# A change to a kernel

A Trainium2 kernel in Tile. Each change is traced through the code before it is run; then its result is given, and at the end why.

## The inputs

From the reference program:

~~~python
D_MODEL = 1024
BATCH = 1
SEQ = 2048
DEPTH = 2
N_A_LAYERS = DEPTH // 2
N_B_LAYERS = DEPTH - N_A_LAYERS
EPS = 1e-6
CHUNK = 128
A_WIDTH = 2 * D_MODEL
A_GROUP_WIDTH = 256
A_GROUPS = A_WIDTH // A_GROUP_WIDTH
HEAD_DIM = 128
DILATED_GROUPS = ((128, 1), (512, 4), (2048, 16))
N_GROUPS = len(DILATED_GROUPS)
Q_HEADS_PER_GROUP = D_MODEL // HEAD_DIM
KV_HEADS_PER_GROUP = 2
Q_PER_KV = Q_HEADS_PER_GROUP // KV_HEADS_PER_GROUP
N_Q_HEADS = N_GROUPS * Q_HEADS_PER_GROUP
N_KV_HEADS = N_GROUPS * KV_HEADS_PER_GROUP
B_WIDTH = Q_HEADS_PER_GROUP * HEAD_DIM
BAND = 128
kernel_name = "yoco_gmlp_dilated_hybrid"
_drawn_inputs = setup_inputs
def setup_inputs(seed: int = 0) -> dict:
    key = jax.random.key(seed)
    ks = jax.random.split(key, 24)
    nrm = lambda k, shape, sc: jax.random.normal(k, shape, jnp.float32) * sc
    D = D_MODEL
    return {
        "x": nrm(ks[0], (BATCH, SEQ, D), 1.0),
        "c": nrm(ks[1], (BATCH, D), 1.0),
        "a_ada_w": nrm(ks[2], (N_A_LAYERS, D, 3 * D), 0.5 * D ** -0.5),
        "a_ada_b": nrm(ks[3], (N_A_LAYERS, 3 * D), 0.01),
        "a_norm_g": 1.0 + nrm(ks[4], (N_A_LAYERS, D), 0.05),
        "a_w_in": nrm(ks[5], (N_A_LAYERS, D, 3 * A_WIDTH), D ** -0.5),
        "a_sgu_g": 1.0 + nrm(ks[6], (N_A_LAYERS, A_WIDTH), 0.05),
        "a_w_spatial": nrm(ks[7], (N_A_LAYERS, A_GROUPS, CHUNK, CHUNK), 0.5 * CHUNK ** -0.5),
        "a_b_spatial": 1.0 + nrm(ks[8], (N_A_LAYERS, A_GROUPS, CHUNK), 0.01),
        "a_w_out": nrm(ks[9], (N_A_LAYERS, A_WIDTH, D), A_WIDTH ** -0.5),
        "kv_ada_w": nrm(ks[10], (D, 2 * D), 0.5 * D ** -0.5),
        "kv_ada_b": nrm(ks[11], (2 * D,), 0.01),
        "kv_norm_g": 1.0 + nrm(ks[12], (D,), 0.05),
        "w_kv": nrm(ks[13], (D, 2 * N_KV_HEADS * HEAD_DIM), D ** -0.5),
        "k_norm_g": 1.0 + nrm(ks[14], (HEAD_DIM,), 0.05),
        "b_ada_w": nrm(ks[15], (N_B_LAYERS, D, 3 * D), 0.5 * D ** -0.5),
        "b_ada_b": nrm(ks[16], (N_B_LAYERS, 3 * D), 0.01),
        "b_norm_g": 1.0 + nrm(ks[17], (N_B_LAYERS, D), 0.05),
        "b_w_in": nrm(ks[18], (N_B_LAYERS, D, N_Q_HEADS * HEAD_DIM + B_WIDTH), D ** -0.5),
        "b_q_norm_g": 1.0 + nrm(ks[19], (N_B_LAYERS, HEAD_DIM), 0.05),
        "b_w_out": nrm(ks[20], (N_B_LAYERS, B_WIDTH, D), B_WIDTH ** -0.5),
    }
def setup_inputs(seed=0):
    import zlib
    import numpy as np
    out = dict(_drawn_inputs(seed))
    spreads = {}
    factors = {'a_ada_b': 8.0,
     'a_norm_g': 5.043,
     'a_sgu_g': 8.0,
     'a_b_spatial': 8.0,
     'kv_ada_b': 8.0,
     'kv_norm_g': 8.0,
     'k_norm_g': 8.0,
     'b_ada_b': 8.0,
     'b_norm_g': 8.0,
     'b_q_norm_g': 8.0}
    for name, (base, spread) in spreads.items():
        noise = np.random.default_rng([zlib.crc32(name.encode()), seed]).standard_normal(out[name].shape)
        drawn = base * np.exp(spread * noise) if base else spread * noise
        out[name] = __import__('jax').numpy.asarray(drawn.astype(out[name].dtype))
    for name, factor in factors.items():
        out[name] = (out[name] * factor).astype(out[name].dtype)
    return out
~~~

## The kernel

This version passes the check below. Parts that the changes do not touch are left out, as marked.

~~~python
from contextlib import ExitStack
import numpy as np
import concourse.bacc as bacc
import concourse.bass as bass
import concourse.tile as tile
from concourse import mybir
from concourse.bass_utils import run_bass_kernel_spmd
from concourse.masks import make_identity
from concourse._compat import with_exitstack
F32 = mybir.dt.float32
F32R = mybir.dt.float32r
AF = mybir.ActivationFunctionType
ALU = mybir.AluOpType
AX = mybir.AxisListType
P = 128
D = 1024
S = 2048
AW = 2048
NQ = 4
TPQ = 4
QT = TPQ * P
NT = S // P
KT = D // P
EPS = 1e-6
NH = 24
DIL = (1, 4, 16)
BIG = 1.0e30
@with_exitstack
def trunk(ctx, tc, out, x, c, a_ada_w, a_ada_b, a_norm_g, a_w_in, a_sgu_g, a_w_spatial,
          a_b_spatial, a_w_out, kv_ada_w, kv_ada_b, kv_norm_g, w_kv, k_norm_g, b_ada_w,
          b_ada_b, b_norm_g, b_w_in, b_q_norm_g, b_w_out, dbg=None):
    nc = tc.nc
    x = x[0]
    out = out[0]
    a_w_in = a_w_in[0]
    a_w_out = a_w_out[0]
    b_w_in = b_w_in[0]
    b_w_out = b_w_out[0]
    cp = ctx.enter_context(tc.tile_pool(name="cp", bufs=1))
    big = ctx.enter_context(tc.tile_pool(name="big", bufs=6))
    wp = ctx.enter_context(tc.tile_pool(name="wp", bufs=8))
    rp = ctx.enter_context(tc.tile_pool(name="rp", bufs=6))
    xp = ctx.enter_context(tc.tile_pool(name="xp", bufs=4))
    ep = ctx.enter_context(tc.tile_pool(name="ep", bufs=6))
    bp = ctx.enter_context(tc.tile_pool(name="bp", bufs=2))
    sp = ctx.enter_context(tc.tile_pool(name="sp", bufs=4))
    tp = ctx.enter_context(tc.tile_pool(name="tp", bufs=8))
    ap_ = ctx.enter_context(tc.tile_pool(name="ap", bufs=2))
    ps = ctx.enter_context(tc.tile_pool(name="ps", bufs=4, space=bass.MemoryType.PSUM))
    dp = ctx.enter_context(tc.tile_pool(name="dp", bufs=1, space=bass.MemoryType.DRAM))
    x1d = dp.tile([S, D], F32, name="x1d")
    kvd = dp.tile([S, 3, 512], F32, name="kvd")
    qd = [dp.tile([S, 2, 520], F32, name=f"qd{g}") for g in range(3)]
    od = [dp.tile([S, D], F32, name=f"od{g}") for g in range(3)]
    std = [dp.tile([S, 16], F32, name=f"std{g}") for g in range(3)]
    zd = dp.tile([S, D], F32, name="zd")
# ... lines 57 to 63 stand in the diff
        for _ in range(n):
            if not fillers:
                return
            g = fillers.pop(0)
            try:
                next(g)
                fillers.append(g)
            except StopIteration:
                pass
    rate = [0, 0]
    def tick(part=1.0):
        rate[1] += rate[0] * part
        n = int(rate[1])
        rate[1] -= n
        fill(n)
    def drain():
        while fillers:
            fill(1)
    def evt(name, dt=F32):
        return ep.tile([P, 512], dt, tag="ev", name=name)
    def pst(name, tag="a"):
        return ps.tile([P, 512], F32, tag=tag, name=name)
    ident = cp.tile([P, P], F32, name="ident")
    make_identity(nc, ident)
    ones = cp.tile([P, 1], F32, name="ones")
    nc.vector.memset(ones, 1.0)
    mhalf = cp.tile([P, 16], F32, name="mhalf")
    nc.vector.memset(mhalf, -0.5)
    def columns(rows, nm):
        vec = evt(f"vec{nm}")
        nc.vector.memset(vec[:, 0:P], 0.0)
        off, o = [], 0
        for r in rows:
            n = r.shape[0] // P
            nc.sync.dma_start(vec[o:o + n, 0:P], r.rearrange("(k p) -> k p", p=P))
            off.append(o)
            o += n
        pv = pst(f"pv{nm}")
        nc.tensor.transpose(pv[:, 0:P], vec[:, 0:P], ident)
        t = cp.tile([P, o], F32, name=f"cols{nm}")
        nc.vector.tensor_copy(t, pv[:, 0:o])
        return [t[:, i:i + r.shape[0] // P] for i, r in zip(off, rows)]
    def load_x(t):
        xt = xp.tile([P, D], F32, tag="xin", name=f"x_{t}")
        nc.sync.dma_start(xt, x[t * P:(t + 1) * P, :])
        return xt
    xts = [load_x(0)]
    c_c, ang_c, aab_c = columns([c[0], a_norm_g[0], a_ada_b[0, 0:2 * D]], "a")
    sc = cp.tile([P, KT], F32, name="sc")
    nc.scalar.activation(sc, c_c, AF.Silu)
    xts += [load_x(t) for t in range(1, TPQ)]
    late = {}
    def late_constants():
        kg, bg, kb, bb, sgu, kn, qn = columns(
            [kv_norm_g, b_norm_g[0], kv_ada_b, b_ada_b[0, 0:2 * D], a_sgu_g[0], k_norm_g,
             b_q_norm_g[0]], "b")
        late.update(kg=kg, bg=bg, kb=kb, bb=bb, sgu=sgu)
        gqk = cp.tile([P, 1], F32, name="gqk")
        nc.vector.tensor_scalar(gqk, kn, qn, float(P) ** -0.5, ALU.mult, ALU.mult)
        b_s = cp.tile([P, 8, P], F32, name="b_s")
        nc.sync.dma_start(b_s, a_b_spatial.rearrange("o g t -> o (g t)").broadcast_to([P, 8 * P])
                          .rearrange("p (g t) -> p g t", g=8))
        late.update(gqk=gqk, b_s=b_s)
    dist = cp.tile([P, 256], F32, name="dist")
    nc.gpsimd.iota(dist, pattern=[[1, 256]], base=-P, channel_multiplier=-1,
                   allow_small_or_imprecise_dtypes=True)
    nc.gpsimd.affine_select(dist, dist, pattern=[[-1, 256]], compare_op=ALU.is_ge,
                            fill=-BIG, base=P, channel_multiplier=1)
    nc.gpsimd.affine_select(dist, dist, pattern=[[1, 256]], compare_op=ALU.is_ge,
                            fill=-BIG, base=0, channel_multiplier=-1)
    slopes = cp.tile([P, NH], F32, name="slopes")
    for h in range(NH):
        nc.gpsimd.memset(slopes[:, h:h + 1], 2.0 ** (-8.0 * (h + 1) / NH) * DIL[h // 8])
    upto = cp.tile([P, P], F32, name="upto")
    nc.gpsimd.memset(upto, 1.0)
    nc.gpsimd.affine_select(upto, upto, pattern=[[1, P]], compare_op=ALU.is_ge, fill=0.0, base=0,
                            channel_multiplier=-1)
    def ada_acc(res, w, c0, nm):
        acc = evt(f"acc_{nm}")
        for k in range(KT):
# ... lines 144 to 159 left out
    def delayed(gen):
        for _ in gen:
            for job in later:
                job[0] -= 1
            while later and later[0][0] <= 0:
                later.pop(0)[1]()
            yield
        while later:
            yield
            later.pop(0)[1]()
    def ada_col(dst, w, c0, bo, nm):
        for h in range(2):
            res = []
            yield from ada_acc(res, w, c0 + h * 512, f"{nm}{h}")
# ... lines 174 to 178 left out
    def ada_affine(dst, w, bo, go, nm):
        yield from ada_col(dst[1], w, 0, bo[:, 0:KT], nm + "sh")
        yield from ada_col(dst[0], w, D, bo[:, KT:2 * KT], nm + "sc")
        later.append([2, lambda: nc.vector.scalar_tensor_tensor(dst[0], dst[0], 1.0, go, ALU.add, ALU.mult)])
    def ada_gate(w, b, i, nm):
        for h in range(2):
            res = []
            cs = slice(h * 512, (h + 1) * 512)
            yield from ada_acc(res, w, 2 * D + h * 512, f"{nm}{h}")
# ... lines 188 to 192 left out
            nc.sync.dma_start(gd[i:i + 1, cs], row)
# ... lines 194 to 202 left out
    def split(hi, lo, src):
        nc.scalar.activation(hi, src, AF.Copy)
        nc.vector.tensor_tensor(lo, src, hi.bitcast(F32), ALU.subtract)
    def wunits(w, k0, n0, nm, nk=KT, ordered=False):
        us = []
        for kk in range(nk):
            u = wp.tile([P, 2, 512], F32R, tag="w", name=f"w_{nm}{kk}")
            raw = rp.tile([P, 512], F32, tag="raw", name=f"raw_{nm}{kk}")
            ld = nc.sync.dma_start(raw, w[(k0 + kk) * P:(k0 + kk + 1) * P, n0:n0 + 512])
            last_ld[0] = ld
            if ordered:
                tc.keep_in_program_order(ld)
            split(u[:, 0, :], u[:, 1, :], raw)
            us.append(u)
        return us
    last_mm, last_ld = [None], [None]
    stores = []
    def store_late(n):
        for s in stores:
            s[0] += 1
        with tc.issue_after(last_ld[0].ins):
            while stores and stores[0][0] >= n:
# ... lines 225 to 228 left out
    def dense(hs, w, n0, nm, evac, early=None, ready=None):
        pts = {}
        for kh, (hh, hl) in enumerate(hs):
            us = wunits(w, kh * KT, n0, f"{nm}_{kh}_") if ready is None else ready
            if len(us) < KT:
                us = us + wunits(w, len(us), n0, f"{nm}_{kh}b_", KT - len(us))
            for pr in range(2):
# ... lines 236 to 238 left out
                for k in range(KT):
                    for t in (2 * pr, 2 * pr + 1):
                        sl = slice(t * P, (t + 1) * P)
                        mm3(pts[t], hh[:, k, sl], hl[:, k, sl], us[k],
# ... lines 243 to 248 left out
                    for t in (2 * pr, 2 * pr + 1):
                        evac(t, pts[t])
    def dense_f(hh, hl, w, n0, nm, evac):
        pts = [pst(f"pd_{nm}_{i}", "d") for i in range(2)]
        for kk in range(0, KT, 4):
            for j in range(0, 4, 2):
                u = wp.tile([P, 2, 2, 256], F32R, tag="w", name=f"w_{nm}{kk + j}")
                raw = rp.tile([P, 2, 256], F32, tag="raw", name=f"raw_{nm}{kk + j}")
                nc.sync.dma_start(
                    raw, w[(kk + j) * P:(kk + j + 2) * P, n0:n0 + 256].rearrange("(k p) n -> p k n", p=P))
                split(u[:, 0], u[:, 1], raw)
                for k in (kk + j, kk + j + 1):
                    for i in range(2):
                        wh = u[:, 0, k % 2, i * P:(i + 1) * P]
                        wl = u[:, 1, k % 2, i * P:(i + 1) * P]
                        nc.tensor.matmul(pts[i], wh, hh[:, k, :], start=k == 0, stop=False)
                        nc.tensor.matmul(pts[i], wh, hl[:, k, :], start=False, stop=False)
                        nc.tensor.matmul(pts[i], wl, hh[:, k, :], start=False, stop=k == KT - 1)
                    tick(0.25)
        for i in range(2):
            evac(i, pts[i])
    def block_of(b):
        return (b_w_in, b * D) if b < 4 else (a_w_in, AW + (b - 4) * D)
    def combine_weights(blocks, where):
        todo = [(b, k) for b in blocks for k in range(4)]
        quads = {}
        def load(i):
            b, k = todo[i]
            w, n0 = block_of(b)
            q = quads[i] = []
            for r in range(2):
                if where == "sums" or where == "both" and i % 2:
                    t = [sum_tile(f"cw{b}{k}{r}{c}")[:, 0:512] for c in range(2)]
                    for c in range(2):
                        nc.sync.dma_start(t[c], w[(4 * r + k) * P:(4 * r + k + 1) * P,
                                                  n0 + c * 512:n0 + (c + 1) * 512])
                else:
                    t = xp.tile([P, 2, 512], F32, tag="xin", name=f"cw{b}{k}{r}")
                    nc.sync.dma_start(t, w[(4 * r + k) * P:(4 * r + k + 1) * P, n0:n0 + D]
                                      .rearrange("p (c n) -> p c n", c=2))
                    t = [t[:, c, :] for c in range(2)]
                q += t
        def combine(i):
            t1, t3, t4, t2 = quads[i]
            e = nc.vector if where == "sums" else nc.gpsimd
            e.tensor_tensor(t1, t3, t1, ALU.subtract)
            e.tensor_tensor(t3, t2, t3, ALU.subtract)
            e.tensor_tensor(t2, t2, t1, ALU.subtract)
            e.tensor_tensor(t4, t4, t2, ALU.subtract)
        def store(i):
            b, k = todo[i]
            t1, t3, t4, t2 = quads.pop(i)
            for j, t in enumerate((t1, t2, t3, t4)):
                nc.sync.dma_start(wt[b][j][k * P:(k + 1) * P, :], t)
            if k == 3:
                combined.add(b)
        for i in range(len(todo) + 2):
            if 0 <= i - 2:
                store(i - 2)
            yield
            if i < len(todo):
                with tc.issue_after(last_ld[0].ins):
                    load(i)
            yield
            if 0 <= i - 1 < len(todo):
                combine(i - 1)
            yield
    combined = set()
    flip = [False]
    jobs, wo = [], {}
    def presplit():
        us, raws = {}, {}
        for i in range(2 * KT + 2):
            if i >= 2:
                nc.sync.dma_start(wod[(i - 2) // KT, (i - 2) % KT], us.pop(i - 2).bitcast(F32))
            if i < 2 * KT:
                n, kk = divmod(i, KT)
                raws[i] = rp.tile([P, 512], F32, tag="raw", name=f"rawo{n}{kk}")
                nc.sync.dma_start(raws[i], b_w_out[kk * P:(kk + 1) * P, n * 512:(n + 1) * 512])
            if 1 <= i <= 2 * KT:
# ... lines 329 to 334 stand in the diff
                q = []
                for r in range(2):
                    t = wp.tile([P, 2, 512], F32, tag="w", name=f"co{h}{k}{r}")
                    nc.sync.dma_start(t, a_w_out[(8 * h + 4 * r + k) * P:(8 * h + 4 * r + k + 1) * P, :]
                                      .rearrange("p (c n) -> p c n", c=2))
                    q += [t[:, c, :] for c in range(2)]
# ... lines 341 to 354 stand in the diff
    def y_op(Q, n):
        return big.tile([P, 2, 2, 4, 256], F32R, tag="big", name=f"yo{Q}{n}")
    def y_sums(f):
        nc.vector.tensor_tensor(f["21"], f["21"], f["22"], ALU.add)
        nc.vector.tensor_tensor(f["11"], f["21"], f["11"], ALU.subtract)
# ... lines 360 to 373 stand in the diff
        def product(pts, a, w, first, then, at=None, rows=()):
            for h in range(2):
                us = nxt.pop() if nxt else weights(w, h)
                if h:
                    store_late(0)
                todo = [(k, i) for k in range(4) for i in range(2)]
                if h in rows:
                    todo.sort(key=lambda ki: ki[1])
                for n, (k, i) in enumerate(todo):
                    sl = slice(i * P, (i + 1) * P)
                    mm3(pts[i], ops[a][:, h, 0, k, sl], ops[a][:, h, 1, k, sl], us[k],
                        first and h + k == 0, h == 1 and k == 3, True)
                    if n % 2 == 0:
                        continue
                    if at and at[0] == 4 * h + n // 2:
                        with tc.issue_after(last_mm[0].ins):
                            at[1]()
                    tick(0.2857)
            nxt.append(then())
        def operand(n, src):
            ops[n] = y_op(Q, n)
            for h in range(2):
                split(ops[n][:, h, 0], ops[n][:, h, 1], fs[h][src])
        def add(o, p, q):
            for i in range(2):
                nc.vector.tensor_tensor(o[i][:, 0:512], p[i], q[i][:, 0:512], ALU.add)
        def copy(pts, t):
            for i in range(2):
                nc.scalar.activation(t[i][:, 0:512], pts[i], AF.Copy)
            return t
        product(x, "11", "11", True, lambda: weights("21", 0), rows=(1,))
        u = copy(x, [sum_tile(f"ou{Q}{i}") for i in range(2)])
        operand("s4", "12")
        product(x, "12", "21", False, lambda: weights("22", 0), rows=(0, 1))
        for i in range(2):
            evac(i, 0, x[i], None)
        operand("s2", "11")
        product(y, "s4", "22", True, lambda: weights("t2", 0))
        q = copy(y, [sum_tile(f"oq{Q}{i}") for i in range(2)])
        operand("s1", "21")
        for f in fs:
            nc.vector.tensor_tensor(f["11"], f["22"], f["11"], ALU.subtract)
        operand("s3", "11")
        product(x, "s2", "t2", True, lambda: weights("t1", 0))
        add(u, x, u)
        operand("22", "22")
        product(y, "s1", "t1", True, lambda: weights("t3", 0), rows=(1,))
        w = [rp.tile([P, 512], F32, tag="raw", name=f"ow{Q}{i}") for i in range(2)]
        add(w, y, u)
        for i in range(2):
            evac(i, 1, w[i], q[i][:, 0:512])
        product(x, "s3", "t3", True, lambda: weights("t4", 0), hook)
        for i in range(2):
            evac(2 + i, 1, x[i], w[i])
        add(u, x, u)
        product(y, "22", "t4", True, after, rows=(1,))
        for i in range(2):
            evac(2 + i, 0, y[i], u[i][:, 0:512])
        return nxt.pop()
    def load_wo(n, q):
        if q % 2 == 0:
            wo[n, q // 2] = big.tile([P, 4, 2, 512], F32R, tag="big", name=f"wo{n}{q // 2}")
        h = q % 2 * 2
        nc.sync.dma_start(wo[n, q // 2][:, h:h + 2].bitcast(F32), wod[n, 2 * q:2 * q + 2].rearrange("k p t c -> p k t c"))
    def sum_tile(nm):
        return tp.tile([P, 520], F32, tag="st", name=f"st_{nm}")
    def dense_s(ops, b, nm, evac):
        x, y = ([pst(f"pd_{nm}{c}{i}", "d") for i in range(2)] for c in "ab")
        if flip[0]:
            x, y = y, x
        flip[0] = not flip[0]
        w, n0 = block_of(b)
        src = {"11": (w, 0, n0), "21": (w, 4, n0), "22": (w, 4, n0 + 512)}
        src.update({f"t{i + 1}": (wt[b][i], 0, 0) for i in range(4)})
        def product(pts, a, w, first):
            us = wunits(*src[w], f"{nm}{w}_", 4)
            store_late(5)
            hh, hl = ops[a]
            for k in range(4):
                for i in range(2):
                    sl = slice(i * P, (i + 1) * P)
                    mm3(pts[i], hh[:, k, sl], hl[:, k, sl], us[k], first and k == 0, k == 3, True)
                tick(0.2857)
            job = jobs.pop(0) if jobs else None
            if job:
                with tc.issue_after(last_ld[0].ins):
                    job()
        def tmp(n):
            return [sum_tile(f"{nm}{n}{i}") for i in range(2)]
        def add(o, p, q):
            for i in range(2):
                nc.vector.tensor_tensor(o[i][:, 0:512], p[i], q[i][:, 0:512], ALU.add)
        product(x, "11", "11", True)
        u2 = tmp("u")
        for i in range(2):
            nc.scalar.activation(u2[i][:, 0:512], x[i], AF.Copy)
        product(y, "s2", "t2", True)
        add(u2, y, u2)
        product(x, "12", "21", False)
        for i in range(2):
            evac(i, x[i], 0)
        product(y, "s3", "t3", True)
        u3 = tmp("v")
        add(u3, y, u2)
        product(x, "s1", "t1", True)
# ... lines 479 to 481 left out
        product(y, "22", "t4", False)
# ... lines 483 to 490 left out
    def dense_s2(ops, bs, nm, evac, late):
        x, y = ([pst(f"pd_{nm}{c}{i}", "d") for i in range(2)] for c in "ab")
        def product(pts, a, b, w, first):
# ... lines 494 to 496 left out
            us = wunits(*src[w], f"{nm}{b}{w}_", 4)
            store_late(5)
            hh, hl = ops[a]
            for k in range(4):
                for i in range(2):
                    sl = slice(i * P, (i + 1) * P)
                    mm3(pts[i], hh[:, k, sl], hl[:, k, sl], us[k], first and k == 0, k == 3, True)
# ... lines 504 to 521 left out
        product(y, "22", b0, "t4", True)
# ... lines 523 to 529 left out
        product(x, "s2", b0, "t2", True)
# ... lines 531 to 535 left out
        for b in bs:
            if b == b1:
                product(x, "22", b, "t4", True)
                w[b] = copy(x, "w1")
                product(y, "s2", b, "t2", True)
# ... lines 541 to 543 left out
            product(x, "s3", b, "t3", True)
# ... lines 545 to 548 left out
            product(y, "s1", b, "t1", True)
# ... lines 550 to 589 left out
    def norm_T2(xts, pr, hk, keep, nm):
# ... lines 591 to 606 left out
        for k2, pt in zip(range(0, KT, 2), pts):
            hf = keep[pr, k2] = sum_tile(f"{nm}{k2}")[:, 0:512].rearrange("p (k t) -> p k t", k=2)
# ... lines 609 to 612 left out
    def make_ops(ops, keep, nm):
# ... lines 614 to 617 left out
        for j in (0, 2):
            js = slice(j, j + 2)
            r0, r1, h0, h1 = (keep[i, j + 4 * c] for i in range(2) for c in range(2))
# ... lines 621 to 639 left out
    def spatial_weights():
        for g in range(8):
# ... lines 642 to 646 left out
            nc.gpsimd.affine_select(wst[:, g, :], wst[:, g, :], pattern=[[1, P]],
                                    compare_op=ALU.is_ge, fill=0.0, base=0, channel_multiplier=-1)
# ... lines 649 to 672 left out
    def sums_A(Q, hA, m):
# ... lines 674 to 688 left out
        def sums():
# ... lines 690 to 693 left out
            split(*ops["s2"], s["s2"])
        return ops, [sums] + [lambda n=n: split(*ops[n], s[n]) for n in ("s3", "s1", "s4")]
# ... lines 696 to 705 left out
    def begin(aff):
# ... lines 707 to 717 left out
        def load_w(c):
            ws[c] = wp.tile([P, 2, 512], F32, tag="w", name=f"wf{c}")
# ... lines 720 to 739 left out
            s4 = pst(f"pc_a{c}")
            for h in range(2):
                for i in range(2):
                    nc.tensor.matmul(s4[:, 2 * h + i:2 * h + i + 1], accs[c][:, h, i * P:(i + 1) * P],
                                     ones, start=True, stop=True)
            k2 = slice(2 * c, 2 * c + 2)
            nc.vector.tensor_tensor(aff[1][:, k2], s4[:, 0:2], aab_c[:, 2 * c:2 * c + 2], ALU.add)
            nc.vector.tensor_tensor(aff[0][:, k2], s4[:, 2:4], aab_c[:, KT + 2 * c:KT + 2 * c + 2], ALU.add)
            last = nc.vector.scalar_tensor_tensor(aff[0][:, k2], aff[0][:, k2], 1.0,
                                                  ang_c[:, 2 * c:2 * c + 2], ALU.add, ALU.mult)
            for kk in range(2):
                for pr in range(2):
                    k = 2 * c + kk
                    act = nc.scalar.activation(hf[:, k, pr * 256:pr * 256 + 256], pcs[c][pr][:, kk, :],
                                               AF.Identity, scale=aff[0][:, k:k + 1], bias=aff[1][:, k:k + 1])
            ends[:] = [last, act]
            return last
        def high(k):
            nc.scalar.activation(hA[0][:, k, :], hf[:, k, :], AF.Copy)
        def low(k):
            nc.vector.tensor_tensor(hA[1][:, k, :], hf[:, k, :], hA[0][:, k, :].bitcast(F32), ALU.subtract)
        def product(k, t):
            return nc.tensor.matmul(pts[t], hf[:, k, t * P:(t + 1) * P], ws[k // 2][:, k % 2, :],
                                    start=k == 0, stop=k == KT - 1)
        sq = sp.tile([P, 16], F32, tag="sqa", bufs=1, name="sqa0")
        rs = []
        def squares(t):
            j = wp.tile([P, D], F32, tag="w", name=f"sqj_a{t}")
            nc.scalar.activation(j, xts[t], AF.Square, accum_out=sq[:, t:t + 1])
            rs.append(rstd_of(sq[:, t:t + 1], 1, D, f"r_a{t}"))
        def scale(t):
            return nc.vector.tensor_scalar(xts[t], xts[t], rs[t][:, 0:1], None, ALU.mult)
        load_aw(0)
        load_w(0)
        for c in range(1, 4):
            load_aw(c)
            load_w(c)
        for t in range(TPQ):
            squares(t)
        for t in range(3):
            last = scale(t)
        with tc.issue_after(last.ins):
            add(0, 0)
            add(0, 1)
        with tc.issue_after(scale(3).ins):
            for k in range(2, KT):
                last = add(0, k)
        transposes(0)
        with tc.issue_after(last.ins):
            last = affine(0)
        for c in range(4):
            more = c + 1 < 4
            if more:
                transposes(c + 1)
                with tc.issue_after(last.ins):
                    if c:
                        low(2 * c - 2)
                        low(2 * c - 1)
                    for k in range(4 if c else 0, KT):
                        last = add(c + 1, k)
                if c + 2 < 4:
                    with tc.issue_after(last.ins):
                        for k in range(4):
                            last = add(c + 2, k)
            for i, (k, t) in enumerate((k, t) for k in (2 * c, 2 * c + 1) for t in range(TPQ)):
                mm = product(k, t)
                if i == 5 and more:
                    with tc.issue_after(mm.ins), tc.issue_after(last.ins):
                        last = affine(c + 1)
            high(2 * c)
            high(2 * c + 1)
        m, sqv = v_tiles(0)
        ev = v_evac(0, m, sqv, 0)
        for t in range(TPQ):
            ev(t, pts[t])
        for k in range(4, KT):
            low(k)
        return hA, m, sqv, ends
    def layer_A(Q, hA, m, sqv, j0):
        if Q:
# ... lines 820 to 829 stand in the diff
        for j in range(j0, 0 if Q else 4):
            with ExitStack() as behind:
                if Q == 0 and j == 1:
                    for i in ends:
                        behind.enter_context(tc.issue_after(i.ins))
                dense([hA], a_w_in, AW + j * 512, f"v{Q}{j}", v_evac(Q, m, sqv, j))
        for t in range(TPQ):
            nc.vector.tensor_reduce(sqv[t][:, 15:16], sqv[t][:, 0:4], AX.X, ALU.add)
            rv = rstd_of(sqv[t][:, 15:16], 1, AW, f"rv{Q}_{t}")
            for h in range(2):
                nc.vector.tensor_scalar(m[h][:, t, :], m[h][:, t, :], rv[:, 0:1], None, ALU.mult)
        mt = [big.tile([P, KT, QT], F32, tag="big", name=f"mt{Q}_{h}") for h in range(2)]
        def mix(e):
            pm = pst(f"pm{Q}_{e}")
            for t in range(TPQ):
                nc.tensor.matmul(pm[:, t * P:(t + 1) * P], m[e // 8][:, t, (e % 8) * P:(e % 8 + 1) * P],
                                 wst[:, e // 2, :], start=True, stop=True)
            nc.vector.scalar_tensor_tensor(
                mt[e // 8][:, e % 8, :].rearrange("p (c t) -> p c t", t=P),
                pm.rearrange("p (c t) -> p c t", t=P), late["sgu"][:, e:e + 1],
                late["b_s"][:, e // 2, :].unsqueeze(1).broadcast_to([P, TPQ, P]), ALU.mult, ALU.add)
        for j in range(8):
            def ev(i, pt, j=j):
                e = 2 * j + i
                mix(e)
                u = evt(f"u{Q}_{e}")
                nc.scalar.activation(u, pt, AF.Gelu_apprx_tanh)
# ... lines 857 to 863 stand in the diff
        for j in range(8):
            if j % 4 == 0 and not fast:
                yT.append((bigr(f"yh{Q}{j}"), bigr(f"yl{Q}{j}")))
            def ev(i, pt, j=j):
                e = 2 * j + i
                z = evt(f"z{Q}_{e}")
                nc.scalar.activation(z, pt, AF.Silu)
                y = mt[e // 8][:, e % 8, :]
                nc.vector.tensor_tensor(y, y, z, ALU.mult)
                if fast:
                    o_ = yo["12" if e % 8 >= 4 else "11"]
                    split(o_[:, e // 8, 0, e % 4, :], o_[:, e // 8, 1, e % 4, :], y[:, 0:256])
                    if e % 8 == 7:
                        y_sums(fs[e // 8])
                    return
                yh, yl = yT[e // 8]
                nc.scalar.activation(yh[:, e % 8, :], y, AF.Copy)
                nc.vector.tensor_tensor(yl[:, e % 8, :], y, yh[:, e % 8, :].bitcast(F32), ALU.subtract)
            dense_f(*hA, a_w_in, 2 * AW + j * 256, f"z{Q}{j}", ev)
        aside[0] = True
# ... lines 884 to 891 stand in the diff
            nc.sync.dma_start(xt, x[(Q * TPQ + t) * P:(Q * TPQ + t + 1) * P, :])
            xts.append(xt)
        sq1 = [sp.tile([P, 16], F32, tag="sq1", name=f"sq1{Q}_{t}") for t in range(TPQ)]
        hk, hb, keep = [], {}, {}
        def operands():
            hk.extend((bigr(f"hkh{Q}"), bigr(f"hkl{Q}")))
            hb.update(new_ops(f"b{Q}"))
        def done(t, n, tmp):
            s_ = slice(n * 512, (n + 1) * 512)
            nc.vector.tensor_tensor(xts[t][:, s_], xts[t][:, s_], tmp, ALU.add)
            nc.scalar.activation(tmp, xts[t][:, s_], AF.Square, accum_out=sq1[t][:, n:n + 1])
            seen[t] += 1
            if seen[t] == 2:
                tt = Q * TPQ + t
                def store():
                    nc.sync.dma_start(x1d[tt * P:(tt + 1) * P, :], xts[t])
                if fast:
                    stores.append([0, store])
                else:
                    store()
                nc.vector.tensor_tensor(sq1[t][:, 2:3], sq1[t][:, 0:1], sq1[t][:, 1:2], ALU.add)
                r = rstd_of(sq1[t][:, 2:3], 1, D, f"r_b{tt}")
                if fast and t == 0:
                    xn = big.tile([P, TPQ, D], F32, tag="big", name=f"xn{Q}")
                    xs.extend(xn[:, i, :] for i in range(TPQ))
                nc.vector.tensor_scalar(xs[t] if fast else xts[t], xts[t], r[:, 0:1], None, ALU.mult)
        xs = []
        seen = [0] * TPQ
        ahead_kv = None
        first = lambda: norm_T2((xs or xts)[0:2], 0, hk, keep, f"b{Q}_1_")
        if fast:
            gbs = [bcast(gd[0:1, n * 512:(n + 1) * 512], f"ga{Q}{n}") for n in range(2)]
            def ev(t, n, a, b):
                tmp = evt(f"xo{Q}_{n}_{t}")
                if b is not None:
                    nc.vector.tensor_tensor(tmp, a, b, ALU.add)
                nc.vector.tensor_tensor(tmp, a if b is None else tmp, gbs[n], ALU.mult)
                done(t, n, tmp)
            ahead_kv = dense_o(Q, yo, fs, ev, (4, lambda: (operands(), first())),
                               lambda: wunits(w_kv, 0, 1024, f"kv{Q}2_0_", 4))
        else:
            operands()
        for n in range(0 if fast else 2):
            gb = bcast(gd[0:1, n * 512:(n + 1) * 512], f"ga{Q}{n}")
            def ev(t, pt, n=n, gb=gb):
                tmp = evt(f"xo{Q}_{n}_{t}")
                nc.vector.tensor_tensor(tmp, pt, gb, ALU.mult)
                done(t, n, tmp)
            dense(yT, a_w_out, n * 512, f"o{Q}{n}", ev,
                  {(1, 2): first} if n else None)
        return hk, hb, keep, lambda: (norm_T2((xs or xts)[2:4], 1, hk, keep, f"b{Q}_3_"), store_late(0)), ahead_kv
    def head_norm_store(pt, nh, nm):
        w = nh * P
        sq = evt(f"hs_{nm}")
        nc.scalar.activation(sq[:, 0:w], pt[:, 0:w], AF.Square)
        s4 = sp.tile([P, 16], F32, tag="sq", name=f"s4_{nm}")
        nc.vector.tensor_reduce(s4[:, 0:nh], sq[:, 0:w].rearrange("p (h d) -> p h d", d=P),
                                AX.X, ALU.add)
        r = rstd_of(s4[:, 0:nh], nh, P, f"hr_{nm}")
        nc.vector.tensor_tensor(sq[:, 0:w].rearrange("p (h d) -> p h d", d=P),
                                pt[:, 0:w].rearrange("p (h d) -> p h d", d=P),
                                r[:, 0:nh].unsqueeze(2).broadcast_to([P, nh, P]), ALU.mult)
        return sq
    def proj_B(Q, hk, hb, keep, rest, ahead, ready):
        def rows(t):
            return slice((Q * TPQ + t) * P, (Q * TPQ + t + 1) * P)
        def kvs(t, g0, n, part):
            return kvd[rows(t), g0:g0 + n // 2, :].rearrange(
                "p g (h two d) -> p g h two d", h=2, two=2)[:, :, :, part, :]
        def ev0(t, pt):
            kt = head_norm_store(pt, 4, f"k0{Q}_{t}").rearrange("p (g h d) -> p g h d", g=2, h=2)
            for g in range(2):
                nc.sync.dma_start(kvs(t, g, 2, 0)[:, 0], kt[:, g])
        def ev1(t, pt):
            kt = head_norm_store(pt, 2, f"k1{Q}_{t}")
            nc.scalar.activation(kt[:, 256:512], pt[:, 256:512], AF.Copy)
            kt = kt.rearrange("p (g h d) -> p g h d", g=2, h=2)
            nc.sync.dma_start(kvs(t, 2, 2, 0)[:, 0], kt[:, 0])
            nc.sync.dma_start(kvs(t, 0, 2, 1)[:, 0], kt[:, 1])
        def ev2(t, pt):
# ... lines 972 to 978 left out
        def q_block(g):
            def ev(t, src, n):
# ... lines 981 to 994 left out
                stores.append([0, lambda: nc.sync.dma_start(qd[g][rows(t), n, :], src)])
# ... lines 996 to 998 left out
        def z_block(_):
            def ev(t, src, n):
                zt = evt(f"zb{n}{Q}_{t}")
                nc.scalar.activation(zt, src[:, 0:512], AF.Silu)
                nc.sync.dma_start(zd[rows(t), n * 512:(n + 1) * 512], zt)
            dense_s(hb, 3, f"z{Q}b", ev)
        ops = make_ops(hb, keep, f"b{Q}")
        rate[0] = 1.7
        kv_block(2, {(0, 1): lambda: (rest(), fillers.insert(0, ops))}, ready)
        kv_block(1)
        for _ in ops:
# ... lines 1010 to 1012 left out
        while 2 not in combined:
            fill(1)
        q_block(2)
        if Q == NQ - 1:
            fillers.append(attend([(2, b) for b in range(16)], lead=16, skew=2))
            rate[0] = 9.2
# ... lines 1019 to 1057 left out
    def att_kv(g, b):
        prev, nk, _ = geom(g, b)
        pool, tag = (wp, "w") if aside[0] else (xp, "xin")
# ... lines 1061 to 1071 left out
        _, nk, _ = geom(g, b)
# ... lines 1073 to 1098 left out
    def att_2(u):
        g, b, kh = u["id"]
        _, nk, hp = geom(g, b)
        w = nk * P
        u["pr"] = []
        for c in range(nk):
# ... lines 1105 to 1140 left out
            if u["wrap"]:
# ... lines 1142 to 1146 left out
                nc.gpsimd.affine_select(prev, prev, pattern=[[0, hp], [1, P]], compare_op=ALU.is_gt,
                                        fill=0.0, base=0, channel_multiplier=-1)
# ... lines 1149 to 1151 left out
        _, nk, hp = geom(g, b)
# ... lines 1153 to 1183 left out
        _, nk, hp = geom(g, b)
# ... lines 1185 to 1204 left out
    def attend_local(Q, wrap=False, alt=False):
        bs = range(4 * Q, 4 * Q + 4)
        yield from attend([(1, b) for b in bs], wrap, 0, 1 + (wrap or alt), wrap or alt)
# ... lines 1208 to 1211 left out
        yield from attend([(0, b) for b in bs], wrap, 3, 1 + (wrap or alt), wrap or alt)
    def attend(blocks, wrap=False, lead=0, skew=1, alt=False):
        us = [{"id": (g, b, kh), "wrap": wrap and geom(g, b)[1] == 2, "alt": alt and kh == 1}
              for g, b in blocks for kh in range(2)]
        def load(i):
            if i < len(us):
                g, b, kh = us[i]["id"]
                if kh == 0:
                    us[i]["kv"] = us[i + 1]["kv"] = att_kv(g, b)
                us[i]["qt"] = att_q(g, b, kh)
        load(0)
        for _ in range(lead):
            yield
        for i in range(len(us) + 2 + skew):
            for k, st in ((2 + skew, att_4), (1 + skew, att_3), (1, att_2), (0, att_1)):
                if 0 <= i - k < len(us):
                    if k == 0:
                        load(i + 1)
                        if i % 2:
                            us[i]["kT"] = us[i - 1]["kT"]
                    st(us[i - k])
# ... lines 1233 to 1236 left out
    def finish():
# ... lines 1238 to 1240 left out
        def weights(t0, t1):
            ts_ = slice(t0, t1)
# ... lines 1243 to 1264 left out
        def load(t):
            pool, tag = (wp, "w") if t else (xp, "xin")
# ... lines 1267 to 1286 left out
        def first():
            yield from weights(0, NT - TPQ)
# ... lines 1289 to 1293 left out
        def last():
            yield from attend_local(NQ - 1, False, True)
            yield from weights(NT - TPQ, NT)
# ... lines 1297 to 1307 left out
        rate[0] = 2.0
# ... lines 1309 to 1311 left out
        rate[0] = 5.0
# ... lines 1313 to 1346 left out
    def rest_of_ada():
        yield from ada_gate(a_ada_w[0], a_ada_b, 0, "ga")
        yield from ada_affine(affk, kv_ada_w, late["kb"], late["kg"], "k")
        yield from ada_affine(affb, b_ada_w[0], late["bb"], late["bg"], "b")
    def side_work():
        yield from delayed(rest_of_ada())
        yield from combine_weights((2, 1, 0, 3), "both")
# ... lines 1354 to 1357 left out
    rate[0] = 2.2
    for Q in range(NQ):
        if Q > 0:
            fillers.append(attend_local(Q - 1, True))
            rate[0] = 0.0
        hk, hb, keep, rest, ahead_kv = layer_A(Q, hA, m, sqv, 1 if Q == 0 else 0)
# ... lines 1364 to 1367 left out
        def ahead(Q=Q):
            if Q + 1 < NQ:
                fillers.append(make_hA(nxt, Q + 1, affa))
                rate[0] = 0.9
# ... lines 1372 to 1375 left out
        proj_B(Q, hk, hb, keep, rest, ahead, ahead_kv)
# ... lines 1377 to 1380 left out
    for _ in nxt["fin"]:
        pass
_INS = ("x", "c", "a_ada_w", "a_ada_b", "a_norm_g", "a_w_in", "a_sgu_g", "a_w_spatial",
        "a_b_spatial", "a_w_out", "kv_ada_w", "kv_ada_b", "kv_norm_g", "w_kv", "k_norm_g",
# ... lines 1385 to 1398 left out
~~~

## The check

Each version is built for the chip and then run in the instruction-level simulator with its race detector on. The run must end, and the outputs must be finite and agree with the reference within bounds. A version can fail by a data race, a semaphore race, a deadlock, NaN or inf, wrong values, a read of memory that it has not written, or a refusal by the build. The simulator fills memory that was never written with NaN and refuses most reads of bytes that still belong to an earlier tile. Tile gives a tile its slot at its first write; tiles of one tag take their slots in the order in which the code first writes them, while other ready work may be reordered; a deadlock over slots is found when the kernel is built.

## Change 1, to the kernel above

~~~diff
--- before.py
+++ after.py
@@ -57,7 +57,7 @@
     gd = dp.tile([2, D], F32, name="gd")
     wod = dp.tile([2, KT, P, 2, 512], F32, name="wod")
     hd = dp.tile([2, P, KT, 256], F32, name="hd")
-    wtd = dp.tile([2, 4, 4, P, 2, 512], F32, name="wtd")
+    wtd = dp.tile([2, 7, 4, P, 2, 512], F32, name="wtd")
     wt = [[dp.tile([512, 512], F32, name=f"wt{b}_{i}") for i in range(4)] for b in range(6)]
     fillers = []
     def fill(n):
@@ -329,6 +329,7 @@
                 us[i - 1] = wp.tile([P, 2, 512], F32R, tag="w", name=f"wos{i - 1}")
                 split(us[i - 1][:, 0, :], us[i - 1][:, 1, :], raws.pop(i - 1))
             yield
+    made = [False]
     def combine_out():
         for h in range(2):
             for k in range(4):
@@ -341,14 +342,19 @@
                 yield
                 yield
                 t1, t3, t4, t2 = q
+                def keep(i, t):
+                    u = wp.tile([P, 2, 512], F32R, tag="w", name=f"cs{h}{k}{i}")
+                    split(u[:, 0, :], u[:, 1, :], t)
+                    yield
+                    nc.sync.dma_start(wtd[h, i, k], u.bitcast(F32))
+                for i, t in ((4, t1), (5, t4), (6, t2)):
+                    yield from keep(i, t)
                 for o, a, b in ((t1, t3, t1), (t3, t2, t3), (t2, t2, t1), (t4, t4, t2)):
                     nc.vector.tensor_tensor(o, a, b, ALU.subtract)
                 yield
                 for i, t in enumerate((t1, t2, t3, t4)):
-                    u = wp.tile([P, 2, 512], F32R, tag="w", name=f"cs{h}{k}{i}")
-                    split(u[:, 0, :], u[:, 1, :], t)
-                    yield
-                    nc.sync.dma_start(wtd[h, i, k], u.bitcast(F32))
+                    yield from keep(i, t)
+        made[0] = True
     def y_parts(mt):
         return [{"11": m[:, 0:4, 0:256], "12": m[:, 4:8, 0:256],
                  "21": m[:, 0:4, 256:512], "22": m[:, 4:8, 256:512]} for m in mt]
@@ -360,14 +366,12 @@
         nc.vector.tensor_tensor(f["12"], f["12"], f["11"], ALU.subtract)
     def dense_o(Q, ops, fs, evac, hook, after):
         x, y = ([pst(f"pd_o{Q}{c}{i}", "d") for i in range(2)] for c in "ab")
-        plain = {"11": (0, 0), "21": (4, 0), "22": (4, 512)}
+        place = {"t1": 0, "t2": 1, "t3": 2, "t4": 3, "11": 4, "21": 5, "22": 6}
         def weights(w, h):
-            if w in plain:
-                return wunits(a_w_out, 8 * h + plain[w][0], plain[w][1], f"o{Q}{w}{h}_", 4)
             us = []
             for k in range(4):
                 u = wp.tile([P, 2, 512], F32R, tag="w", name=f"w_o{Q}{w}{h}_{k}")
-                last_ld[0] = nc.sync.dma_start(u.bitcast(F32), wtd[h, int(w[1]) - 1, k])
+                last_ld[0] = nc.sync.dma_start(u.bitcast(F32), wtd[h, place[w], k])
                 us.append(u)
             return us
         nxt = []
@@ -820,10 +824,10 @@
             ops, sums = sums_A(Q, hA, m)
             ev = [v_evac(Q, m, sqv, j) for j in range(4)]
             dense_s2(ops, (4, 5), f"v{Q}", lambda b, t, src, n: ev[2 * (b - 4) + n](t, src[:, 0:512]), sums)
-            rate[0] = 4.1 if Q == 1 else 2.75 if Q == 2 else 2.3
+            rate[0] = 5.0 if Q == 1 else 2.75 if Q == 2 else 2.4
             if Q == 1:
                 fillers.append(combine_out())
-            if Q == 1:
+            if Q == 3:
                 fillers.append(ada_gate(b_ada_w[0], b_ada_b, 1, "gb"))
             if Q == 2:
                 fillers.append(presplit())
@@ -857,7 +861,7 @@
                 nc.vector.tensor_tensor(mt[e // 8][:, e % 8, :], mt[e // 8][:, e % 8, :], u, ALU.mult)
             dense_f(*hA, a_w_in, j * 256, f"u{Q}{j}", ev)
         yT, yo = [], {}
-        fast = Q >= 2
+        fast = Q >= 1
         fs = y_parts(mt)
         if fast:
             yo = {n: y_op(Q, n) for n in ("11", "12")}
@@ -884,8 +888,10 @@
         if Q == 0:
             fillers.append(combine_weights((4, 5), "sums"))
             rate[0] = 2.2
+        while fast and not made[0]:
+            fill(1)
         if Q:
-            rate[0] = 2.3 if Q == 1 else 2.3 if Q == 2 else 2.0
+            rate[0] = 2.1 if Q == 1 else 2.3 if Q == 2 else 2.2
         xts = []
         for t in range(TPQ):
             xt = xp.tile([P, D], F32, tag="xin", name=f"xr{Q}_{t}")
~~~

### Trace

1. The hunks in order:
   - `wtd` grows from `[2, 4, 4, P, 2, 512]` to `[2, 7, 4, P, 2, 512]` in DRAM.
   - A flag `made` is added.
   - `combine_out` gains generator `keep`, with three extra split-and-store passes into planes 4, 5 and 6 (tag "w"), and sets `made[0]` at its end.
   - `dense_o.weights` loads every block from `wtd`, through `place`.
   - The rates in `layer_A` change, and the "gb" gate moves from Q 1 to Q 3.
   - `fast` becomes `Q >= 1`.
   - A loop `while fast and not made[0]: fill(1)` is added, and later rates change.

2. Does `place` name the right block? In `combine_out` the row tile is `8 * h + 4 * r + k` and `q` receives two column halves per r. So `t1` is rows 8h+k, columns 0-511. `t3` is the same rows, columns 512-1023. `t4` is rows 8h+4+k, columns 0-511, and `t2` is those rows, columns 512-1023. The old table had "11" at (0, 0), "21" at (4, 0) and "22" at (4, 512), which are t1, t4 and t2. The new tuple `((4, t1), (5, t4), (6, t2))` with `"11": 4, "21": 5, "22": 6` matches. The old index `int(w[1]) - 1` gave t1 to t4 planes 0 to 3, and `place` keeps that.

3. Are the plain values copied before the in-place subtractions? `keep` runs `split(..., t)` for all three before `nc.vector.tensor_tensor(o, a, b, ALU.subtract)` overwrites t1. The split reads t on ScalarE and VectorE; both precede the overwrite in program order, and Tile orders a write after those reads. The second group enumerates (t1, t2, t3, t4) after the subtractions, planes 0 to 3, as before. The split is the same one that `wunits` applied to `raw`, so the operands carry the same bits.

4. Are h and k right inside `keep`, a closure? It is consumed by `yield from` inside the same loop trip, so h and k cannot move on. The name of `u`, `cs{h}{k}{i}`, takes i from 0 to 6 without repetition. The maximum index is `wtd[1, 6, 3]`, within `[2, 7, 4]`.

5. Is every plane written before its first read? For h 0..1 and k 0..3, seven stores each give 56 stores, covering the whole tensor. `made[0] = True` is reached only after the store of h 1, k 3, i 3, because `yield from` runs `keep` to its end, its store included. The new while loop stands before `dense_o` in program order, so all loads in `weights` are traced after all stores. Tile adds the waits between a DRAM write and a later read. For Q 2 and 3 the flag is already True.

6. Can the while loop spin for ever during the build? `fill` returns at once if `fillers` is empty. `combine_out` is appended at Q 1 before the u stage, and leaves the list only by StopIteration, which follows the flag. While the flag is False the generator is therefore in the list, and round-robin reaches it. Per (h, k) there are 2 + 3 + 1 + 4 = 10 visible yields, about 80 in all. The u and z stages give 16 × 8 × 0.25 = 32 parts, times 5.0 = 160 steps, so little remains for the loop.

7. Tag "w" has 8 slots. Can the longer life of the two raw tiles block it? For each (h, k) the raws live over three more yields, plus one `cs` tile awaiting its store, so three slots. `dense_f` takes one tile per pair of k and frees it after its matmuls, with one or two live. That leaves room even for the first (h 0, k 0), a middle (h 0, k 3) and the last trip. Each tile's last reader is traced without needing a later allocation of eight tiles. The loop drains `combine_out` before `dense_o` begins with its groups of four, so the 4 + 4 prefetch never meets those raws. Attention may put tiles in `wp` once `aside[0]` is True; the lines with its shapes are left out.

8. Does Q 1 suit the fast path elsewhere? `yo` takes two "big" tiles in place of yT's four; `y_parts(mt)` reads mt, written for all e by `mix` and the u and z stages. The Q > 0 branch of `layer_A`, with `dense_s2`, is common to Q 1 and 2. "st" tiles: `ou` and `oq` make four, and `norm_T2` for pr 0 keeps four (k2 = 0, 2, 4, 6), total 8 of 8. Could another "st" user still hold a slot at Q 1? `combine_weights` uses `sum_tile`, but `(2, 1, 0, 3)` and `(4, 5)` feed blocks used by `proj_B` at Q 0 and by `dense_s2` at Q 1, before this point. The waits for some of those blocks are in left-out lines; all their loads precede the final `combined.add`. No "st" user beyond those of Q 2 appears.

9. PSUM in `dense_o`: x and y take four "d" banks and the rest use four "a" banks, as at Q 2. The accumulation flags of `product` are unchanged.

10. Deferred x1d stores at Q 1: `stores.append([0, store])` holds `xts[t]`. The normalised rows go to `xn`, so xts is not overwritten, and `store_late(0)` in the returned lambda flushes it. The closure takes `tt` per call of `done`. `ahead_kv` is now a list of four at Q 1; `dense` extends it with `wunits(w, len(us), ...)`, four more from k = 4, for `kv_block(2)` at column 1024.

11. The moved gate: is `gd[1]` written before `finish` reads it? `gd[0]` for layer A comes from `rest_of_ada` and is untouched. The "gb" generator is queued in `layer_A` at Q 3, with 32 × 2.4 ≈ 77 steps shared by two fillers, about 38 for it against two halves of 4 yields each. `dense_o` and `proj_B` give more before `finish`. The store `nc.sync.dma_start(gd[i:i + 1, cs], row)` stands at the indentation of the loop body, so it does not rest on `later` being run by `delayed`. The read of row 1 is in left-out lines of `finish`, after Q 3's `layer_A`.

12. Rates only move where fillers are traced. `attend_local(0, True)` may finish sooner or later, but its sources, kvd and qd for Q 0, were stored in `proj_B` of Q 0.

13. Weighing: no fault is established. The riskiest new access is `last_ld[0] = nc.sync.dma_start(u.bitcast(F32), wtd[h, place[w], k])` at Q 1, closed by `while fast and not made[0]`. The residual risks are slot pressure in "w" and the unseen read of `gd[1]`. The forecast is that the run ends with values in bounds.

Verdict before the run: it passes the check (chance of passing: 85 in 100).

### Result

The version passed the check.

## Why change 1 passed

A near version produced NaN or inf:

~~~text
NonfiniteError: wtd_105 has 131072 nan elements, 100%
~~~

From that version to this one:

~~~diff
--- before.py
+++ after.py
@@ -343,12 +343,16 @@
                 yield
                 t1, t3, t4, t2 = q
+                def keep(i, t):
+                    u = wp.tile([P, 2, 512], F32R, tag="w", name=f"cs{h}{k}{i}")
+                    split(u[:, 0, :], u[:, 1, :], t)
+                    yield
+                    nc.sync.dma_start(wtd[h, i, k], u.bitcast(F32))
+                for i, t in ((4, t1), (5, t4), (6, t2)):
+                    yield from keep(i, t)
                 for o, a, b in ((t1, t3, t1), (t3, t2, t3), (t2, t2, t1), (t4, t4, t2)):
                     nc.vector.tensor_tensor(o, a, b, ALU.subtract)
                 yield
                 for i, t in enumerate((t1, t2, t3, t4)):
-                    u = wp.tile([P, 2, 512], F32R, tag="w", name=f"cs{h}{k}{i}")
-                    split(u[:, 0, :], u[:, 1, :], t)
-                    yield
-                    nc.sync.dma_start(wtd[h, i, k], u.bitcast(F32))
+                    yield from keep(i, t)
         made[0] = True
     def y_parts(mt):
@@ -364,8 +368,5 @@
         x, y = ([pst(f"pd_o{Q}{c}{i}", "d") for i in range(2)] for c in "ab")
         place = {"t1": 0, "t2": 1, "t3": 2, "t4": 3, "11": 4, "21": 5, "22": 6}
-        plain = {"11": (0, 0), "21": (4, 0), "22": (4, 512)}
         def weights(w, h):
-            if Q == 1 and w in plain:
-                return wunits(a_w_out, 8 * h + plain[w][0], plain[w][1], f"o{w}{h}_", 4)
             us = []
             for k in range(4):
@@ -392,6 +393,4 @@
                         with tc.issue_after(last_mm[0].ins):
                             at[1]()
-                    if Q == 1 and w in plain and (h not in rows or i):
-                        nc.sync.dma_start(wtd[h, place[w], k], us[k].bitcast(F32))
                     tick(0.2857)
             nxt.append(then())
@@ -826,5 +825,5 @@
             ev = [v_evac(Q, m, sqv, j) for j in range(4)]
             dense_s2(ops, (4, 5), f"v{Q}", lambda b, t, src, n: ev[2 * (b - 4) + n](t, src[:, 0:512]), sums)
-            rate[0] = 4.0 if Q == 1 else 2.75 if Q == 2 else 2.4
+            rate[0] = 5.0 if Q == 1 else 2.75 if Q == 2 else 2.4
             if Q == 1:
                 fillers.append(combine_out())
@@ -893,5 +892,5 @@
             fill(1)
         if Q:
-            rate[0] = 2.2 if Q == 1 else 2.3 if Q == 2 else 2.2
+            rate[0] = 2.1 if Q == 1 else 2.3 if Q == 2 else 2.2
         xts = []
         for t in range(TPQ):
~~~

The new loads in `weights` take every block of `wtd`, planes 4, 5 and 6 included, so each `wtd[h, place[w], k]` must be stored first. Here `for i, t in ((4, t1), (5, t4), (6, t2))` with `yield from keep(i, t)` runs inside the h and k loops, before the in-place subtractions: 2 × 4 × 3 = 24 plain stores and 32 combined ones, all 56 blocks. `while fast and not made[0]` makes sure that the last of them is traced before `dense_o`.

The near version stored the plain planes inside `product` at Q 1, below `if n % 2 == 0: continue`. Where h is not in `rows`, odd n gives i = 1 and every k. Where h is in `rows`, `todo` is sorted by i, so odd n gives (1,0), (3,0), (1,1), (3,1). The test `(h not in rows or i)` then stores k = 1 and 3 only. For "11" at h = 1 and "21" at both h, k = 0 and 2 were never written. Q 1 did not notice, as it used `wunits`; Q 2 reads them from DRAM.

The message fits: 131072 = 128 × 2 × 512, one whole block, 100% NaN. Likely it is `wtd[1, 4, 0]`, the first missing block that Q 2 loads; the message gives no index. The rule comes from the check: memory never written holds NaN.

On a chip. No chip run of this version is shown, and a pass in the simulator leaves that open.

The trace in hindsight. The forecast was right. Step 5 decided it: 2 × 4 × 7 = 56 stores against 2 × 7 × 4 = 56 blocks, with the flag set after the last. Steps 2 and 3 add that the planes carry the right halves, copied before the subtractions.

Recounted: 10 yields per (h, k), 80 in all; 32 parts × 5.0 = 160 steps; 32 × 2.4 = 76.8.

The slot account of step 7, the "st" users of step 8 and the `gd[1]` read and yield count of step 11 rested partly on left-out lines. The pass settles only their outcome for the checker: no slot deadlock arose and no unwritten row was read. It does not confirm the counts themselves.

To carry over. When a store meant to fill a cache is placed in a loop that reorders its items and skips some trips with `continue`, list the indices that reach the store for each ordering, and compare them with every block that a later pass reads.
